# A change to a kernel

A Trainium2 kernel in Tile. Each change is traced through the code before it is run; then its result is given, and at the end why.

## The inputs

From the reference program:

~~~python
D_MODEL = 1024
BATCH = 1
SEQ = 512
DEPTH = 1
CHUNK = 64
MAX_STREAM_CHUNKS = 64
POOL_WINDOWS = (2, 4, 8, 16)
POOL_GROUPS = len(POOL_WINDOWS)
D_POOL = D_MODEL // 2
POOL_GW = D_POOL // POOL_GROUPS
D_CONV = D_MODEL // 2
CONV_WIDTH = 31
N_HEADS = 8
QK_NOPE = 64
QK_ROPE = 32
V_HEAD = 64
Q_LORA = 384
KV_LORA = 256
ROPE_THETA = 10000.0
Q_BLOCK = 128
N_BRANCH = 3
OFF_CONV = D_POOL
OFF_Q = OFF_CONV + 2 * D_CONV
OFF_KV = OFF_Q + Q_LORA
OFF_KR = OFF_KV + KV_LORA
OFF_GATE = OFF_KR + QK_ROPE
D_IN = OFF_GATE + N_BRANCH * D_MODEL
IN_SPLITS = (OFF_CONV, OFF_Q, OFF_KV, OFF_KR, OFF_GATE)
N_EXPERTS = 16
N_GROUPS = 4
EXPERTS_PER_GROUP = N_EXPERTS // N_GROUPS
TOPK_GROUPS = 1
TOP_K = 2
D_EXPERT = 512
MOE_BLOCK = 128
D_PLE = 256
DEEPNORM_ALPHA = (2 * DEPTH) ** 0.25
DEEPNORM_BETA = (8 * DEPTH) ** -0.25
LN_EPS = 1e-5
RMS_EPS = 1e-6
kernel_name = 'hybrid_pool_conv_mla_moe_deepnorm'
~~~

The reference program's inputs, by name, type and shape:

~~~text
x: float32 [1, 512, 1024]
p: float32 [1, 1, 512, 256]
positions: int32 [1, 512]
ln_in_g: float32 [1024]
ln_in_b: float32 [1024]
w_in: float32 [1, 1024, 5280]
b_gate: float32 [1, 3, 1024]
pool_w: float32 [1, 4, 128, 128]
pool_scale: float32 [1, 512]
pool_proj: float32 [1, 512, 1024]
conv_dw: float32 [1, 31, 512]
conv_b: float32 [1, 512]
conv_ln_g: float32 [1, 512]
conv_ln_b: float32 [1, 512]
conv_proj: float32 [1, 512, 1024]
q_norm_g: float32 [1, 384]
w_uq: float32 [1, 384, 768]
kv_norm_g: float32 [1, 256]
w_ukv: float32 [1, 256, 1024]
mla_proj: float32 [1, 512, 1024]
w_out: float32 [1, 1024, 1024]
ln1_g: float32 [1, 1024]
ln1_b: float32 [1, 1024]
w_router: float32 [1024, 16]
router_bias: float32 [16]
exp_w_up: float32 [1, 16, 1024, 1024]
exp_w_down: float32 [1, 16, 512, 1024]
ple_proj: float32 [1, 256, 1024]
ple_gate: float32 [1, 1024, 1024]
ln2_g: float32 [1, 1024]
ln2_b: float32 [1, 1024]
~~~

## The kernel

This version passes the check below. Parts that the changes do not touch are left out, as marked.

~~~python
import itertools
import math
from contextlib import ExitStack
import concourse.bass as bass
import concourse.tile as tile
from concourse import mybir
from concourse._compat import with_exitstack
from concourse.masks import make_identity
F32 = mybir.dt.float32
F32R = mybir.dt.float32r
BF = mybir.dt.bfloat16
I32 = mybir.dt.int32
AF = mybir.ActivationFunctionType
OP = mybir.AluOpType
AX = mybir.AxisListType
PSUM = bass.MemoryType.PSUM
DRAM = bass.MemoryType.DRAM
P = 128
T = 512
D = 1024
KD = D // P
NT = T // P
NH = 8
E = 16
F = 512
CW = 31
ALPHA = 2.0 ** 0.25
LN_EPS = 1e-5
RMS_EPS = 1e-6
OFF_CONV = 512
OFF_Q = 1536
OFF_GATE = 2208
D_IN = 5280
SCALE = 96 ** -0.5
NEG = -1e30
PLO = (0, 240, 502, 764, 1024)
NU = 12
NV = 11
NR = 8
NS = 6
NX = 3
PLE_AT = (1, 3)
NR3 = 7
def sl(i, n=P):
    return slice(i * n, (i + 1) * n)
@with_exitstack
def trunk_kernel(ctx: ExitStack, tc: tile.TileContext, a, out, dbg=None):
    nc = tc.nc
    dbg = dbg or {}
    def pool(stack, name, side="left", **kw):
        return stack.enter_context(tc.tile_pool(name=name, bufs=1, side=side, reuse_waits="tile", **kw))
    const = pool(ctx, "const")
    small = pool(ctx, "small")
    ring = pool(ctx, "ring")
    psum = pool(ctx, "psum", space=PSUM)
    dram = pool(ctx, "dram", space=DRAM)
    mix, mrg, late, late2 = ExitStack(), ExitStack(), ExitStack(), ExitStack()
    pers = pool(ctx, "pers")
    gen = pool(mix, "gen")
    right = pool(mrg, "right", side="right")
    h_d = dram.tile([T, D], F32, name="h_d")
    h1_d = dram.tile([T, D], F32, name="h1_d")
    mg_d = dram.tile([D, T], F32, name="mg_d")
    th_d = dram.tile([D, T], F32, name="th_d")
    acc_d = dram.tile([T + P, D], F32, name="acc_d")
    def unit(name, shape, dt=F32R):
        return gen.tile([P] + list(shape), dt, name=name, tag="u", bufs=NU)
    def punit(name, shape, dt=F32R):
        return pers.tile([P] + list(shape), dt, name=name, tag="v", bufs=NV)
    def runit(name, shape, dt=F32R):
        return right.tile([P] + list(shape), dt, name=name, tag="r", bufs=NR)
    def wide(name, n=T, dt=F32):
        return gen.tile([P, n], dt, name=name, tag="s", bufs=NS)
    def keep2k(name, n=T, dt=F32):
        return gen.tile([P, n], dt, name=name, tag="zc", bufs=6)
    def tiny(name, n, bufs=3, dt=F32):
        return small.tile([P, n], dt, name=name, bufs=bufs)
    def acc(name):
        return psum.tile([P, 512], F32, name=name, tag="acc", bufs=4)
    def trp(name, dt=F32):
        return psum.tile([P, 512], dt, name=name, tag="tr", bufs=2)
    def rows(v, i0, n):
        return bass.AP(tensor=v.tensor, offset=v.offset + i0 * P, ap=[[P, n], [1, P]])
    def bcast(v, off, n):
        return bass.AP(tensor=v.tensor, offset=v.offset + off, ap=[[0, P], [1, n]])
    def tok(v, tt, n, w):
        return bass.AP(tensor=v.tensor, offset=v.offset + tt * P * w, ap=[[w, P], [1, n]])
    def wsrc(v, off, ld, nk, ncol):
        return bass.AP(tensor=v.tensor, offset=v.offset + off, ap=[[ld, P], [P * ld, nk], [1, ncol]])
    def split(raw, hi, lo, scale=None):
        if scale is None:
            nc.scalar.activation(hi, raw, AF.Copy)
            nc.vector.tensor_tensor(out=lo, in0=raw, in1=hi.bitcast(F32), op=OP.subtract)
        else:
            nc.scalar.activation(hi, raw, AF.Copy, scale=scale)
            nc.vector.scalar_tensor_tensor(out=lo, in0=raw, scalar=scale, in1=hi.bitcast(F32),
                                           op0=OP.mult, op1=OP.subtract)
    def mm3(o, lhs, rhs, first, last):
        nc.tensor.matmul(o, lhs[0], rhs[0], start=first, stop=False)
        nc.tensor.matmul(o, lhs[0], rhs[1], start=False, stop=False)
        nc.tensor.matmul(o, lhs[1], rhs[0], start=False, stop=last)
    ALL = slice(None)
    def pair(hl, *idx):
        return hl[0][idx], hl[1][idx]
    chunks = []
    ready = {}
    def want(key, name, off, ld, nk, ncol, alloc=None, gains=None):
        chunks.append((key, name, off, ld, nk, ncol, alloc, gains))
    def ring_hl(nk, ncol):
        return [ring.tile([P, nk, ncol], F32R, name=n, tag=n, bufs=3) for n in ("whi", "wlo")]
    raws = []
    raw_limit = [0]
    emitted = [0]
    def raw_tile(key, shape):
        if key[0] in ("wo", "pg", "pp"):
            return punit("raw", shape, F32)
        return gen.tile([P] + shape, F32, name="raw", tag="raw", bufs=3)
    def emit_raw():
        key, name, off, ld, nk, ncol = chunks[len(raws)][:6]
        if key[:2] == ("pg", 0):
            raw = punit("raw", [nk, E + ncol], F32)
            nc.sync.dma_start(raw[:, :, :E], wsrc(a["w_router"], key[2] * 4 * P * E, E, nk, E))
            nc.sync.dma_start(raw[:, :, E:], wsrc(a[name], off, ld, nk, ncol))
        else:
            raw = raw_tile(key, [nk, ncol])
            nc.sync.dma_start(raw, wsrc(a[name], off, ld, nk, ncol))
        raws.append(raw)
    def emit_chunk():
        i = emitted[0]
        emitted[0] += 1
        key, alloc, gains = chunks[i][0], chunks[i][6], chunks[i][7]
        while len(raws) <= i:
            emit_raw()
        raw = raws[i]
        nk, ncol = raw.shape[1:]
        hl = (alloc or ring_hl)(nk, ncol)
        if gains is None:
            split(raw, hl[0], hl[1])
        else:
            for k in range(nk):
                split(raw[:, k, :], hl[0][:, k, :], hl[1][:, k, :], vcol(*gains[k]))
        ready[key] = hl
    def take(key, ahead=2):
        i = next(i for i, c in enumerate(chunks) if c[0] == key)
        while emitted[0] < min(i + 1 + ahead, len(chunks)):
            emit_chunk()
        while len(raws) < min(i + 4, raw_limit[0]):
            emit_raw()
        return ready.pop(key)
    def junk(n):
        return gen.tile([P, D], BF, name="jk", tag="fa", bufs=1)[:, :n]
# ... lines 152 to 165 left out
    def layer_norm(x, g, b):
        nm, rs = layer_stats(x, D)
        nc.vector.scalar_tensor_tensor(out=x, in0=x, scalar=nm, in1=g, op0=OP.add, op1=OP.mult)
        nc.vector.scalar_tensor_tensor(out=x, in0=x, scalar=rs, in1=b, op0=OP.mult, op1=OP.add)
    def load_gb(g, b, alloc):
        r = []
        for n, v in (("lng", g), ("lnb", b)):
            t = alloc(n, [D], F32)
            nc.sync.dma_start(t, bcast(v, 0, D))
            r.append(t)
        return r
    def dump(name, tt, src):
        if name in dbg:
            nc.gpsimd.dma_start(dbg[name][sl(tt), :], src)
    xt = []
    def load_x(tt):
        x = punit("xt", [D], F32)
        nc.sync.dma_start(x, tok(a["x"], tt, D, D))
        xt.append(x)
    load_x(0)
    gb_in = load_gb(a["ln_in_g"], a["ln_in_b"], punit)
    for tt in range(1, NT):
        load_x(tt)
    ident = const.tile([P, P], F32, name="ident")
    make_identity(nc, ident)
    mhalf = const.tile([P, 8], F32, name="mhalf")
    nc.vector.memset(mhalf, -0.5)
    vr = gen.tile([64, P], F32, name="vr", tag="s", bufs=NS)
# ... lines 194 to 201 left out
    dwr = gen.tile([32, 512], F32, name="dwr", tag="s", bufs=NS)
    nc.scalar.dma_start(dwr[:CW, :], bass.AP(tensor=a["conv_dw"].tensor, offset=a["conv_dw"].offset,
                                              ap=[[512, CW], [1, 512]]))
    pos_i = small.tile([P, NT], I32, name="pos_i", bufs=1)
    nc.scalar.dma_start(pos_i, bass.AP(tensor=a["positions"].tensor, offset=a["positions"].offset,
                                       ap=[[1, P], [P, NT]]))
    for m in range(4):
        want(("ca", m), "w_in", OFF_CONV + P * m, D_IN, KD, P)
        want(("cg", m), "w_in", OFF_CONV + 512 + P * m, D_IN, KD, P)
    for q in range(4):
        want(("lq", q), "w_in", OFF_Q + 2 * q * P * D_IN, D_IN, 2, 384,
             alloc=lambda nk, nc_: [punit(f"wlq{s}", [nk, nc_]) for s in range(2)])
    for q in range(3):
        want(("lk", q), "w_in", OFF_Q + 384 + 3 * q * P * D_IN, D_IN, min(3, KD - 3 * q), 288,
             alloc=lambda nk, nc_: [runit(f"wlk{s}", [nk, nc_]) for s in range(2)])
    for m in range(4):
        want(("pu", m), "w_in", P * m, D_IN, KD, P)
    def want_qkv(hf):
        want(("uq", hf, 0), "w_uq", 384 * hf, 768, 2, 384, gains=[("q_norm_g", 0), ("q_norm_g", 1)])
        want(("uq", hf, 1), "w_uq", 384 * hf + 2 * P * 768, 768, 1, 384, gains=[("q_norm_g", 2)])
        want(("ukv", hf), "w_ukv", 512 * hf, D, 2, 512, gains=[("kv_norm_g", 0), ("kv_norm_g", 1)])
    def want_gates(br, proj):
        for m in range(KD):
            want(("gl", br, m), "w_in", OFF_GATE + br * D + P * m, D_IN, KD, P)
            if proj and m % 2 == 0:
                want(("pj", br, m // 2), proj, P * m, D, 4, 256)
# ... lines 228 to 232 left out
    want_gates(2, "mla_proj")
    for m in range(0, KD, 2):
        want(("pj", 1, m // 2), "conv_proj", P * m, D, 4, 256)
    for n in range(2):
        for q in range(4):
            want(("wo", n, q), "w_out", 2 * q * P * D + 512 * n, D, 2, 512,
                 alloc=(lambda nk, nc_: [res.tile([P, nk, nc_], F32R, name=f"wres{s}", bufs=1) for s in range(2)])
                 if (n, q) == (1, 3) else None)
    for q in range(4):
        if q == 2:
# ... lines 243 to 246 left out
    def new_T(name, alloc):
        return [[alloc(f"{name}{s}{q}", [2, T]) for q in range(KD // 2)] for s in range(2)]
    def kT_of(hl, k, cols):
        return hl[0][k // 2][:, k % 2, cols], hl[1][k // 2][:, k % 2, cols]
    def transpose_split(src, tt, hl):
        for q in range(4):
            pp = trp("tp")
            for k in range(2):
                nc.tensor.transpose(pp[:, sl(k)], src[:, sl(2 * q + k)], ident)
            split(pp[:, :256].rearrange("p (k c) -> p k c", k=2), hl[0][q][:, :, sl(tt)], hl[1][q][:, :, sl(tt)])
    hT = new_T("hT", unit)
    for tt in range(NT):
# ... lines 259 to 262 left out
    def w_in_tile(o, w, cols=ALL):
        for k in range(KD):
            mm3(o[:, cols], pair(w, ALL, k, ALL), kT_of(hT, k, cols), k == 0, k == KD - 1)
    vec = const.tile([P, nvec], F32, name="vec")
    pv = trp("pv")
    nc.tensor.transpose(pv[:, :nvec], vr[:nvec, :], ident[:nvec, :nvec])
    nc.vector.tensor_copy(vec, pv[:, :nvec])
    vhalf = const.tile([P, nvec], F32, name="vhalf")
    nc.vector.tensor_scalar(vhalf, vec, 0.5, None, op0=OP.mult)
    dw = const.tile([P, 4, 32], F32, name="dw")
# ... lines 273 to 277 left out
    def vcol(name, i, half=False):
        c = vo[name] + i
        return (vhalf if half else vec)[:, c:c + 1]
    zs = [keep2k(f"z{m}", CW - 1 + T) for m in range(4)]
    for z in zs:
# ... lines 283 to 289 left out
    def conv_tile(key):
        if key in first:
            return first[key][0]
        ps = acc("c1")
        w_in_tile(ps, take(key))
        return ps
    for m in range(4):
        pa = conv_tile(("ca", m))
        pg = conv_tile(("cg", m))
        th = wide("th")
        nc.scalar.activation(th, pg, AF.Tanh, scale=0.5)
        nc.vector.scalar_tensor_tensor(out=zs[m][:, CW - 1:], in0=th, scalar=1.0, in1=pa, op0=OP.add, op1=OP.mult)
    cvs = [None] * 4
    def taps():
        for m0 in (0, 2):
            for i in range(CW):
                for m in (m0, m0 + 1):
                    z = zs[m]
                    if i == 0:
                        cvs[m] = keep2k(f"cv{m}")
                        nc.vector.tensor_scalar(cvs[m], z[:, 0:T], dw[:, m, 0:1], vcol("conv_b", m),
                                                op0=OP.mult, op1=OP.add)
                    else:
                        nc.vector.scalar_tensor_tensor(out=cvs[m], in0=z[:, i:i + T], scalar=dw[:, m, i:i + 1],
                                                       in1=cvs[m], op0=OP.mult, op1=OP.add)
                    yield
    tap_it = taps()
    def tap(n):
        for _ in range(n):
            next(tap_it, None)
    def conv_norm():
        nrm = []
        for tt in range(NT):
# ... lines 323 to 327 left out
            nc.vector.tensor_tensor(out=nb, in0=nm, in1=rs, op=OP.mult)
            n = wide("cnrm")
            nc.scalar.activation(n, pp, AF.Identity, scale=rs, bias=nb)
            nrm.append(n)
        hl = [[unit(f"cvh{s}{q}", [2, T]) for q in range(2)] for s in range(2)]
        for m in range(4):
            pp = trp("cb")
            for tt in range(NT):
                nc.tensor.transpose(pp[:, sl(tt)], nrm[tt][:, sl(m)], ident)
            th = wide("th")
            nc.scalar.activation(th, pp, AF.Tanh, scale=vcol("conv_ln_g", m, True), bias=vcol("conv_ln_b", m, True))
            uh = wide("uh")
            nc.scalar.activation(uh, pp, AF.Identity, scale=vcol("conv_ln_g", m, True),
                                 bias=vcol("conv_ln_b", m, True))
# ... lines 342 to 344 left out
    posf = const.tile([P, NT], F32, name="posf")
    nc.vector.tensor_copy(posf, pos_i)
    invf = const.tile([P, 16], F32, name="invf")
    for j in range(16):
        nc.gpsimd.memset(invf[:, j:j + 1], float(10000.0 ** (-j / 16.0)))
    ang = const.tile([P, NT, 16], F32, name="ang")
    for tt in range(NT):
        nc.vector.tensor_scalar(ang[:, tt, :], invf, posf[:, tt:tt + 1], None, op0=OP.mult)
    cs = const.tile([P, 2, NT, 16], F32, name="cs")
# ... lines 354 to 357 left out
    for s, (turn, lag) in enumerate(((0.25, 0.5 * math.pi), (0.0, 0.0))):
        kk = small.tile([P, NT, 16], F32, name="kk", bufs=2)
        nc.vector.tensor_scalar(kk, ang, 1.0 / (2.0 * math.pi), turn, op0=OP.mult, op1=OP.add)
        nc.vector.tensor_scalar(kk, kk, magic, magic, op0=OP.add, op1=OP.subtract)
        rr = small.tile([P, NT, 16], F32, name="rr", bufs=2)
# ... lines 363 to 369 left out
    cos2 = const.tile([P, NT, 2, 16], F32, name="cos2")
    sin2 = const.tile([P, NT, 2, 16], F32, name="sin2")
# ... lines 372 to 375 left out
    def rope(o, x, tt, n):
        c = cos2[:, tt:tt + 1]
        s = sin2[:, tt:tt + 1]
        if n > 1:
            c = c.to_broadcast([P, n, 2, 16])
            s = s.to_broadcast([P, n, 2, 16])
        ta = small.tile([P, n, 2, 16], F32, name="ropea", tag=f"ropea{n}", bufs=2)
        tb = small.tile([P, n, 2, 16], F32, name="ropeb", tag=f"ropeb{n}", bufs=2)
        nc.vector.tensor_tensor(out=ta, in0=x, in1=c, op=OP.mult)
        nc.vector.tensor_tensor(out=tb, in0=x, in1=s, op=OP.mult)
        nc.vector.tensor_tensor(out=o[:, :, 0, :], in0=ta[:, :, 0, :], in1=tb[:, :, 1, :], op=OP.add)
        nc.vector.tensor_tensor(out=o[:, :, 1, :], in0=ta[:, :, 1, :], in1=tb[:, :, 0, :], op=OP.add)
    rcnt = const.tile([P, 16], F32, name="rcnt")
# ... lines 389 to 392 left out
    wlk = [take(("lk", q)) for q in range(3)]
    cT = [(unit if k < 4 else punit)(f"cT{k}", [2, T]) for k in range(5)]
    krot = const.tile([P, NT, 1, 2, 16], F32, name="krot")
    for tt in range(NT):
        pq = acc("pq")
        pk = acc("pk")
        for k in range(KD):
            mm3(pq[:, :384], kT_of(hT, k, sl(tt)), pair(wlq[k // 2], ALL, k % 2, ALL), k == 0, k == KD - 1)
        for k in range(KD):
            mm3(pk[:, :288], kT_of(hT, k, sl(tt)), pair(wlk[k // 3], ALL, k % 3, ALL), k == 0, k == KD - 1)
        ss = tiny("ss", 2)
        jk = wide("jk")
        nc.scalar.activation(jk[:, :384], pq[:, :384], AF.Square, accum_out=ss[:, 0:1])
        jk = wide("jk")
        nc.scalar.activation(jk[:, :256], pk[:, :256], AF.Square, accum_out=ss[:, 1:2])
        ms = tiny("ms", 2)
# ... lines 409 to 411 left out
        nc.gpsimd.tensor_tensor(out=rr, in0=ms, in1=mhalf[:, :2], op=OP.pow)
        latq = wide("latq", 384)
        nc.scalar.activation(latq, pq[:, :384], AF.Copy, scale=rr[:, 0:1])
        latk = wide("latk", 256)
        nc.scalar.activation(latk, pk[:, :256], AF.Copy, scale=rr[:, 1:2])
        rope(krot[:, tt], pk[:, 256:288].rearrange("p (n s i) -> p n s i", n=1, s=2), tt, 1)
        for k in range(5):
            pp = trp("tl")
            src = latq[:, sl(k)] if k < 3 else latk[:, sl(k - 3)]
            nc.tensor.transpose(pp[:, :P], src, ident)
            split(pp[:, :P], cT[k][:, 0, sl(tt)], cT[k][:, 1, sl(tt)])
    mh = [[runit(f"mx{s}{q}", [2, T]) for q in range(2)] for s in range(2)]
    pm = [[runit(f"pm{s}{q}", [2, T]) for q in range(2)] for s in range(2)]
    def pool_group(ps, g):
        win = 2 << g
        u = wide("pu", 8 + T)
        nc.gpsimd.memset(u[:, :8], 0.0)
        nc.scalar.activation(u[:, 8:], ps, AF.Copy)
        s0 = u
        step = 1
        while step < win:
            s1 = wide("pu2", 8 + T)
            nc.gpsimd.memset(s1[:, :8], 0.0)
            nc.vector.tensor_tensor(out=s1[:, 8:], in0=s0[:, 8:], in1=s0[:, 8 - step:8 + T - step], op=OP.add)
            s0 = s1
            step *= 2
        mx = wide("mixed")
        nc.vector.scalar_tensor_tensor(out=mx, in0=s0[:, 8:], scalar=1.0 / win, in1=u[:, 8:],
                                       op0=OP.mult, op1=OP.subtract)
# ... lines 441 to 444 left out
    def pool_map(g):
        ps = acc("pg")
        mm3(ps, pair(pw, ALL, g, ALL), (mh[0][g // 2][:, g % 2, :], mh[1][g // 2][:, g % 2, :]), True, True)
        split(ps, pm[0][g // 2][:, g % 2, :], pm[1][g // 2][:, g % 2, :], vcol("pool_scale", g))
# ... lines 449 to 453 left out
    def qkv(hf):
# ... lines 455 to 458 left out
        for tt in range(NT):
# ... lines 460 to 467 left out
            k3 = pk.rearrange("p (h c) -> p h c", h=4)
            qa = wide("qa", 384).rearrange("p (h c) -> p h c", h=4)
            nc.scalar.activation(qa[:, :, :64], q3[:, :, :64], AF.Copy)
            rope(qa[:, :, 64:].rearrange("p h (s i) -> p h s i", s=2),
                 q3[:, :, 64:].rearrange("p h (s i) -> p h s i", s=2), tt, 4)
            ka = wide("ka", 384).rearrange("p (h c) -> p h c", h=4)
            nc.scalar.activation(ka[:, :, :64], k3[:, :, :64], AF.Copy)
            nc.vector.tensor_copy(ka[:, :, 64:],
# ... lines 476 to 488 left out
    def attend(t, h, qp):
# ... lines 490 to 494 left out
        if j == 0 and qp == 0:
            fas[h // 2] = gen.tile([P, T], F32, name="fa", tag="fa", bufs=1)
        fa = fas[h // 2]
        nk = 2 * qp + 2
        ph = [[gen.tile([P, 2, 256], F32R, name=f"pT{s}", tag="pt", bufs=5) for s in range(2)] for _ in range(qp + 1)]
        for s in range(2):
            nc.gpsimd.memset(ph[qp][s][:, 1, 0:P].bitcast(F32), 0.0)
        for qb in (2 * qp, 2 * qp + 1):
            n = P * (qb + 1)
            nn = max(n, 256)
            ps = psum.tile([P, 512], F32, name="sc", tag="sc", bufs=2)
# ... lines 506 to 511 left out
            nc.vector.tensor_scalar(nb, mx, -SCALE, None, op0=OP.mult)
            pr = wide("pr")
            sm = tiny("sm", 1)
            nc.scalar.activation(pr[:, :n], ps[:, :n], AF.Exp, scale=SCALE, bias=nb, accum_out=sm)
# ... lines 516 to 525 left out
        po = psum.tile([P, 512], F32, name="po", tag="sc", bufs=2)
        for s in range(2):
            for kt in range(nk):
                nc.tensor.matmul(po[:, :256], v_[:, kt, j].rearrange("p s c -> p (s c)"), ph[kt // 2][s][:, kt % 2, :],
                                 start=(s == 0 and kt == 0), stop=(s == 1 and kt == nk - 1))
        tm = wide("tm", 256)
        nc.scalar.activation(tm[pb:pb + 64], po[64:128, :256], AF.Copy)
        nc.vector.tensor_tensor(out=fa[pb:pb + 64, sl(qp, 256)], in0=po[0:64, :256], in1=tm[pb:pb + 64], op=OP.add)
# ... lines 534 to 539 left out
    def gate(br, m):
        ps = acc("gl")
        w_in_tile(ps, take(("gl", br, m)))
        th = wide("th")
        nc.scalar.activation(th, ps, AF.Tanh, scale=0.5, bias=vcol("b_gate", br * KD + m, True))
        return th
    wp = {}
    def project(br, m, src, th, part):
        if m % 2 == 0:
            wp[br] = take(("pj", br, m // 2))
        py = acc("y")
        for k in range(4):
            mm3(py, pair(wp[br], ALL, k, sl(m % 2)), (src(0, k), src(1, k)), k == 0, k == 3)
        nc.vector.scalar_tensor_tensor(out=th, in0=th, scalar=1.0, in1=py, op0=OP.add, op1=OP.mult)
        if part:
            pt_ = wide("part")
            nc.gpsimd.dma_start(pt_, mg_d[sl(m), :])
            nc.vector.tensor_tensor(out=th, in0=th, in1=pt_, op=OP.add)
    t0 = qkv(0)
    pw = take(("pw",), 0)
    for g in range(4):
        pool_map(g)
    for m in range(KD):
        th = gate(0, m)
        project(0, m, lambda s, k: pm[s][k // 2][:, k % 2, :], th, False)
# ... lines 565 to 567 left out
    t1 = qkv(1)
    for m in range(KD):
        th = gate(1, m)
        nc.gpsimd.dma_start(th_d[sl(m), :], th)
        attend(t1, 4 + m // 2, m % 2)
        tap(5)
    for m in range(KD):
        th = gate(2, m)
        project(2, m, lambda s, k: att[k // 2][s][:, k % 2, :], th, True)
# ... lines 577 to 580 left out
    mT = new_T("mT", runit)
    for m in range(KD):
        th = wide("thc")
        nc.gpsimd.dma_start(th, th_d[sl(m), :])
        project(1, m, lambda s, k: cvh[s][k // 2][:, k % 2, :], th, True)
# ... lines 586 to 590 left out
    moe = pool(ctx, "moe")
    lateA = pool(late, "lateA")
    res = pool(late2, "res")
    def lunit(name, shape, dt=F32R):
        return lateA.tile([P] + list(shape), dt, name=name, bufs=1)
    def wide(name, n=T, dt=F32):
        return moe.tile([P, n], dt, name=name, tag="s", bufs=4)
    def junk(n):
        return moe.tile([P, D], BF, name="jk", tag="s", bufs=4)[:, :n]
    def rt(n, *s, dt=F32):
        return moe.tile([P] + list(s), dt, name=n, bufs=1)
    zr = wide("zr")
    nc.gpsimd.memset(zr, 0.0)
    for n in range(2):
        nc.gpsimd.dma_start(acc_d[T:T + P, sl(n, 512)], zr)
    gb1 = load_gb(a["ln1_g"], a["ln1_b"], lambda n, s_, dt: res.tile([P] + s_, dt, name=n, bufs=1))
    h1T = new_T("h1T", lunit)
    h1 = []
    for tt in range(NT):
        h1.append(res.tile([P, D], F32, name=f"h1{tt}", bufs=1))
        nc.gpsimd.dma_start(h1[tt], h_d[sl(tt), :])
    pT = [lunit(f"pT{s}", [2, T]) for s in range(2)]
    pt = [wide(f"pt{j}").rearrange("p (t c) -> p t c", t=2) for j in range(2)]
    for j in range(2):
        nc.sync.dma_start(pt[j], bass.AP(tensor=a["p"].tensor, offset=a["p"].offset + j * 2 * P * 256,
# ... lines 616 to 633 left out
    def w_out_tiles(n, q, tt, w):
        for k in range(2):
            mm3(ps[n, tt], kT_of(mT, 2 * q + k, sl(tt)), pair(w, ALL, k, ALL), q == 0 and k == 0, q == 3 and k == 1)
    def w_out_done(n, tt):
        hr = h1[tt][:, sl(n, 512)]
        nc.vector.scalar_tensor_tensor(out=hr, in0=hr, scalar=ALPHA, in1=ps[n, tt], op0=OP.mult, op1=OP.add)
    for tt in range(NT):
# ... lines 641 to 643 left out
        for tt in range(NT):
            w_out_tiles(0, q, tt, w)
    for tt in range(NT):
# ... lines 647 to 649 left out
        for tt in range(NT):
# ... lines 651 to 655 left out
    def norm1(tt):
        ps[1, tt] = acc("wo")
        for q in range(4):
            w_out_tiles(1, q, tt, w2[q])
        w_out_done(1, tt)
        layer_norm(h1[tt], *gb1)
        nc.gpsimd.dma_start(h1_d[sl(tt), :], h1[tt])
        dump("h1", tt, h1[tt])
    norm1(0)
    for tt in range(1, NT):
# ... lines 666 to 669 left out
    def ple_store():
        for tt, q, th in ples:
            nc.gpsimd.dma_start(acc_d[sl(tt), PLO[q]:PLO[q + 1]], th, accum_op=OP.add)
        ples.clear()
    def ple(q):
        c0 = E if q == 0 else 0
        n = PLO[q + 1] - PLO[q]
        w = [take(("pg", q, j), 0) for j in range(2)]
        wp = take(("pp", q), 0)
        for tt in range(NT):
            if q == 0 and tt == 2:
                transpose_split(h1[3], 3, h1T)
                mrg.close()
            ps = acc("plg")[:, :c0 + n]
            for k in range(KD):
                mm3(ps, kT_of(h1T, k, sl(tt)), pair(w[k // 4], ALL, k % 4, ALL), k == 0, k == KD - 1)
            if q == 0:
                nc.scalar.activation(aff[:, tt, :], ps[:, :E], AF.Tanh, scale=0.5)
            th = wide("th", n)
            nc.scalar.activation(th, ps[:, c0:], AF.Tanh, scale=0.5)
            pe = psum.tile([P, 512], F32, name="pe", tag="sc", bufs=2)[:, :n]
            for k in range(2):
                mm3(pe, (pT[0][:, k, sl(tt)], pT[1][:, k, sl(tt)]), pair(wp, ALL, k, ALL), k == 0, k == 1)
            nc.vector.scalar_tensor_tensor(out=th, in0=th, scalar=1.0, in1=pe, op0=OP.add, op1=OP.mult)
            ples.append((tt, q, th))
    ple(0)
    for tt in range(NT):
        nc.scalar.activation(h1[tt], h1[tt], AF.Copy, scale=ALPHA)
        nc.gpsimd.dma_start(acc_d[sl(tt), :], h1[tt])
    late2.close()
    moer = pool(ctx, "moer", side="right")
    nc.vector.tensor_scalar(aff, aff, 1.0, 0.5, op0=OP.add, op1=OP.mult)
    sel = rt("sel", NT, E)
    nc.vector.tensor_tensor(out=sel, in0=aff, in1=rbias[:, None, :].to_broadcast([P, NT, E]), op=OP.add)
    s4 = sel.rearrange("p t (g e) -> p (t g) e", e=4)
    pr6 = rt("pr6", NT * 4, 6)
    nc.vector.tensor_tensor(out=pr6[:, :, 0:3], in0=s4[:, :, 0:3], in1=s4[:, :, 1:4], op=OP.add)
    nc.vector.tensor_tensor(out=pr6[:, :, 3:5], in0=s4[:, :, 0:2], in1=s4[:, :, 2:4], op=OP.add)
    nc.vector.tensor_tensor(out=pr6[:, :, 5:6], in0=s4[:, :, 0:1], in1=s4[:, :, 3:4], op=OP.add)
    gs = rt("gs", NT, 4)
    nc.vector.tensor_reduce(out=gs.rearrange("p t g -> p (t g)"), in_=pr6, axis=AX.X, op=OP.max)
    def first_max(v, n, name, o=None):
        mx = rt(name + "m", NT)
        nc.vector.tensor_reduce(out=mx, in_=v, axis=AX.X, op=OP.max)
        if o is None:
            o = rt(name, NT, n)
        nc.vector.tensor_tensor(out=o, in0=v, in1=mx[:, :, None].to_broadcast([P, NT, n]), op=OP.is_equal)
        nc.vector.tensor_tensor(out=o, in0=o, in1=desc[:, None, :n].to_broadcast([P, NT, n]), op=OP.mult)
        nc.vector.tensor_reduce(out=mx, in_=o, axis=AX.X, op=OP.max)
        nc.vector.tensor_tensor(out=o, in0=desc[:, None, :n].to_broadcast([P, NT, n]),
                                in1=mx[:, :, None].to_broadcast([P, NT, n]), op=OP.is_equal)
        return o
    keep = first_max(gs, 4, "keep")
    selm = rt("selm", NT, E)
    sm4 = selm.rearrange("p t (g e) -> p (t g) e", e=4)
    def per_expert(v):
        return v.rearrange("p t g -> p (t g)")[:, :, None].to_broadcast([P, NT * 4, 4])
    nc.vector.tensor_tensor(out=sm4, in0=s4, in1=per_expert(keep), op=OP.mult)
    off = rt("off", NT, 4)
    nc.vector.tensor_scalar(off, keep, 1.0, 1e30, op0=OP.subtract, op1=OP.mult)
    nc.vector.tensor_tensor(out=sm4, in0=sm4, in1=per_expert(off), op=OP.add)
    rv = [rt(f"rv{c}", NT, 3, E) for c in range(2)]
    oh = [rv[c][:, :, 2, :] for c in range(2)]
    first_max(selm, E, "oh0", oh[0])
    selm2 = rt("selm2", NT, E)
    nc.vector.scalar_tensor_tensor(out=selm2, in0=oh[0], scalar=-2e30, in1=selm, op0=OP.mult, op1=OP.add)
    first_max(selm2, E, "oh1", oh[1])
    ohb = rt("ohb", NT, E, dt=BF)
    nc.vector.tensor_tensor(out=ohb, in0=oh[0], in1=oh[1], op=OP.add)
    pps = trp("pos")
    for tt in range(NT):
        o = pps[:, sl(tt, E)]
        for t2 in range(tt + 1):
            nc.tensor.matmul(o, tri if t2 == tt else ones, ohb[:, t2, :], start=t2 == 0, stop=t2 == tt)
    wts = rt("wts", NT, 2)
    tmpa = rt("tmpa", NT, E)
    for c in range(2):
        nc.vector.tensor_tensor(out=tmpa, in0=aff, in1=oh[c], op=OP.mult)
        nc.vector.tensor_reduce(out=wts[:, :, c], in_=tmpa, axis=AX.X, op=OP.add)
    wsum = rt("wsum", NT)
    nc.vector.tensor_reduce(out=wsum, in_=wts, axis=AX.X, op=OP.add)
    nc.vector.reciprocal(wsum, wsum)
    nc.vector.tensor_tensor(out=wts, in0=wts, in1=wsum[:, :, None].to_broadcast([P, NT, 2]), op=OP.mult)
    for c in range(2):
        nc.vector.tensor_tensor(out=rv[c][:, :, 0, :], in0=oh[c], in1=tokid[:, :, None].to_broadcast([P, NT, E]),
                                op=OP.mult)
        nc.vector.tensor_tensor(out=rv[c][:, :, 1, :], in0=oh[c], in1=wts[:, :, c:c + 1].to_broadcast([P, NT, E]),
                                op=OP.mult)
    pos = rt("pos", NT, E)
    nc.vector.tensor_copy(pos.rearrange("p t e -> p (t e)"), pps[:, :NT * E])
    pk_ = rt("pk", NT, 2)
    tmp = rt("tmpw", NT, E)
    pslot = trp("slot")
    avs = []
    for c in range(2):
        nc.vector.tensor_tensor(out=tmp, in0=pos, in1=oh[c], op=OP.mult)
        nc.vector.tensor_reduce(out=pk_[:, :, c], in_=tmp, axis=AX.X, op=OP.add)
        av = wide("av").rearrange("p (t s) -> p t s", t=NT)
        nc.vector.tensor_tensor(out=av, in0=slotf[:, None, :].to_broadcast([P, NT, P]),
                                in1=pk_[:, :, c:c + 1].to_broadcast([P, NT, P]), op=OP.is_equal)
        for tt in range(NT):
            nc.tensor.matmul(pslot[:, :48], av[:, tt, :], rv[c][:, tt].rearrange("p a e -> p (a e)"),
                             start=(c == 0 and tt == 0), stop=(c == 1 and tt == NT - 1))
    gidx = rt("gidx", E, dt=I32)
    nc.vector.tensor_scalar(gidx, pslot[:, :E], float(T), None, op0=OP.add)
    sv = rt("sv", 3, E)
    nc.vector.tensor_copy(sv.rearrange("p a e -> p (a e)"), pslot[:, :48])
    sif = rt("sif", E)
    nc.vector.tensor_scalar(sif, sv[:, 2, :], -1.0, 1.0, op0=OP.mult, op1=OP.add)
    nc.vector.scalar_tensor_tensor(out=sif, in0=sif, scalar=trash, in1=sv[:, 0, :], op0=OP.mult, op1=OP.add)
    sidx = rt("sidx", E, dt=I32)
    nc.vector.tensor_scalar(sidx, sif, float(T), None, op0=OP.add)
    pcn = trp("cnt")
    for tt in range(NT):
        nc.tensor.matmul(pcn[:, :E], ones, ohb[:, tt, :], start=tt == 0, stop=tt == NT - 1)
    over = rt("over", E)
    nc.vector.tensor_scalar(over, pcn[:, :E], 128.0, None, op0=OP.is_gt)
    for j in (2, 3):
        nc.vector.scalar_tensor_tensor(out=over, in0=pcn[:, :E], scalar=128.0 * j, in1=over, op0=OP.is_gt, op1=OP.add)
    nov = rt("nov", 1)
    nc.vector.tensor_reduce(out=nov, in_=over, axis=AX.X, op=OP.add)
    novi = rt("novi", 1, dt=I32)
    nc.vector.tensor_copy(novi, nov)
    xgs = [moer.tile([P, D], F32, name=f"xg{i}", bufs=1) for i in range(2)]
    for x in xgs:
        nc.gpsimd.memset(x, 0.0)
    xg_next = itertools.cycle(xgs)
    def gather(si):
        xg = next(xg_next)
        nc.gpsimd.indirect_dma_start(out=xg, out_offset=None, in_=h1_d[:, :],
                                     in_offset=bass.IndirectOffsetOnAxis(ap=si, axis=0),
                                     bounds_check=T - 1, oob_is_err=False)
        return xg
    def flip(xg):
        xe = [moer.tile([P, KD, P], F32R, name=f"xe{s}", bufs=2) for s in range(2)]
        for q in range(2):
            pp = trp("tx")
            for k in range(4):
                nc.tensor.transpose(pp[:, sl(k)], xg[:, sl(4 * q + k)], ident)
            split(pp.rearrange("p (k c) -> p k c", k=4), xe[0][:, sl(q, 4), :], xe[1][:, sl(q, 4), :])
        return xe
    def up_proj(xe, w_up, up, count):
        for _ in range(count):
            k, n, w = next(w_up)
            mm3(up[n], pair(xe, ALL, k, ALL), w, k == 0, k == KD - 1)
    def up_start(e, xe):
        up = [acc("up") for _ in range(2)]
        w_up = stream(a["exp_w_up"], e * D * D, KD)
        up_proj(xe, w_up, up, KD)
        return up, w_up, xe
    def glu(up):
        s = wide("s")
        nc.scalar.activation(s, up[0], AF.Silu)
        nc.vector.tensor_tensor(out=s, in0=s, in1=up[1], op=OP.mult)
        return s
    def down_proj(s, w_dn):
        pp = trp("ta")
        for k in range(4):
            nc.tensor.transpose(pp[:, sl(k)], s[:, sl(k)], ident)
        ae = [moer.tile([P, 4, P], F32R, name=f"ae{s_}", bufs=1) for s_ in range(2)]
        split(pp.rearrange("p (k c) -> p k c", k=4), ae[0], ae[1])
        dn = [psum.tile([P, 512], F32, name="dn", tag="sc", bufs=2) for _ in range(2)]
        for k, n, w in w_dn:
            mm3(dn[n], pair(ae, ALL, k, ALL), w, k == 0, k == 3)
        return dn
    def scatter(dn, wt, si):
        yb = moer.tile([P, D], F32, name="yb", bufs=2)
        for n in range(2):
            nc.scalar.activation(yb[:, sl(n, 512)], dn[n], AF.Copy, scale=wt)
        nc.gpsimd.indirect_dma_start(out=acc_d[:, :], out_offset=bass.IndirectOffsetOnAxis(ap=si, axis=0),
                                     in_=yb, in_offset=None, compute_op=OP.add)
    counth = [0]
    raw_slots = [(pers, "v", NV), (moe, "mr2", 2), (moer, "mr3", 1)]
    raw_turn = []
    def mraw_tile(shape):
        if not raw_turn:
            raw_turn.extend(r for r in raw_slots for _ in range(r[2]))
        pl, tag, n = raw_turn.pop(0)
        return pl.tile([P] + shape, F32, name="mraw", tag=tag, bufs=n)
    def moe_hl():
        i = counth[0] % (3 + NX)
        counth[0] += 1
        if i < 3:
            return ring_hl(2, 512)
        return [moer.tile([P, 2, 512], F32R, name=n, bufs=NX) for n in ("xhi", "xlo")]
    def stream(v, off, nk):
        for n in range(2):
            for q in range(nk // 2):
                raw = mraw_tile([2, 512])
                nc.sync.dma_start(raw, wsrc(v, off + 2 * q * P * D + 512 * n, D, 2, 512))
                hl = moe_hl()
                split(raw, hl[0], hl[1])
                for k in range(2):
                    yield 2 * q + k, n, pair(hl, ALL, k, ALL)
    def row_stream(v, base, nk):
        for k in range(nk):
            raw = mraw_tile([2, 512])
            ix = small.tile([P, 1], I32, name="ix", bufs=4)
            nc.vector.tensor_scalar(ix, base, float(k * P), None, op0=OP.add)
            nc.gpsimd.indirect_dma_start(out=raw.rearrange("p n c -> p (n c)"), out_offset=None,
                                         in_=v.rearrange("l e k n -> (l e k) n"),
                                         in_offset=bass.IndirectOffsetOnAxis(ap=ix, axis=0))
            hl = moe_hl()
            split(raw, hl[0], hl[1])
            for n in range(2):
                yield k, n, pair(hl, ALL, n, ALL)
    def extra_block(i, cum, cume, eid, lane):
        def st(n, *s, dt=F32):
            return moe.tile([P] + list(s), dt, name=n, tag="x" + n, bufs=1)
        es = st("es", E)
        nc.vector.tensor_scalar(es, cum, float(i), None, op0=OP.is_le)
        le = st("le", E)
        nc.vector.tensor_scalar(le, cume, float(i), None, op0=OP.is_gt)
        nc.vector.tensor_tensor(out=es, in0=es, in1=le, op=OP.mult)
        eb = st("eb", 2, E)
        nc.vector.tensor_tensor(out=eb[:, 0, :], in0=es, in1=eid, op=OP.mult)
        nc.vector.tensor_scalar(eb[:, 1, :], cum, -1.0, float(i + 1), op0=OP.mult, op1=OP.add)
        nc.vector.tensor_tensor(out=eb[:, 1, :], in0=eb[:, 1, :], in1=es, op=OP.mult)
        er = st("er", 2)
        nc.vector.tensor_reduce(out=er, in_=eb, axis=AX.X, op=OP.add)
        shift = st("shift", 1)
        nc.vector.tensor_scalar(shift, er[:, 1:2], float(P), None, op0=OP.mult)
        pslot = trp("slot")
        for c in range(2):
            for tt in range(NT):
                hit = st("hit", E)
                nc.vector.tensor_tensor(out=hit, in0=oh[c][:, tt, :], in1=es, op=OP.mult)
                rv = st("rvx", 3)
                nc.vector.tensor_reduce(out=rv[:, 2:3], in_=hit, axis=AX.X, op=OP.add)
                nc.vector.tensor_tensor(out=rv[:, 0:1], in0=rv[:, 2:3], in1=tokid[:, tt:tt + 1], op=OP.mult)
                nc.vector.tensor_tensor(out=rv[:, 1:2], in0=rv[:, 2:3], in1=wts[:, tt, c:c + 1], op=OP.mult)
                sp = st("sp", 1)
                nc.vector.tensor_tensor(out=sp, in0=pk_[:, tt, c:c + 1], in1=shift, op=OP.subtract)
                av = wide("av", P)
                nc.vector.tensor_scalar(av, slotf, sp, None, op0=OP.is_equal)
                nc.tensor.matmul(pslot[:, :3], av, rv, start=(c == 0 and tt == 0), stop=(c == 1 and tt == NT - 1))
        sx = st("sx", 3)
        nc.vector.tensor_copy(sx, pslot[:, :3])
        sf = st("sf", 1)
        nc.vector.tensor_scalar(sf, sx[:, 2:3], -1.0, 1.0, op0=OP.mult, op1=OP.add)
        nc.vector.scalar_tensor_tensor(out=sf, in0=sf, scalar=trash, in1=sx[:, 0:1], op0=OP.mult, op1=OP.add)
        si = st("si", 1, dt=I32)
        nc.vector.tensor_scalar(si, sf, float(T), None, op0=OP.add)
        bu = st("bu", 1)
        nc.vector.tensor_scalar(bu, er[:, 0:1], float(D), lane, op0=OP.mult, op1=OP.add)
        bd = st("bd", 1)
        nc.vector.tensor_scalar(bd, er[:, 0:1], float(F), lane, op0=OP.mult, op1=OP.add)
        up = [acc("up") for _ in range(2)]
        up_proj(flip(gather(si)), row_stream(a["exp_w_up"], bu, KD), up, 2 * KD)
        scatter(down_proj(glu(up), row_stream(a["exp_w_down"], bd, 4)), sx[:, 1:2], si)
    def overflow():
        n_extra = nc.values_load(novi[0:1, 0:1], min_val=0, max_val=7)
        with tc.If(n_extra > 0):
            eid = rt("eid", E)
            nc.gpsimd.iota(eid, pattern=[[1, E]], base=0, channel_multiplier=0, allow_small_or_imprecise_dtypes=True)
            lane = rt("lane", 1)
            nc.gpsimd.iota(lane, pattern=[[0, 1]], base=0, channel_multiplier=1, allow_small_or_imprecise_dtypes=True)
            cume = rt("cume", E)
            nc.vector.tensor_copy(cume[:, 0:1], over[:, 0:1])
            for j in range(1, E):
                nc.vector.tensor_tensor(out=cume[:, j:j + 1], in0=cume[:, j - 1:j], in1=over[:, j:j + 1], op=OP.add)
            cum = rt("cum", E)
            nc.vector.tensor_tensor(out=cum, in0=cume, in1=over, op=OP.subtract)
            for i in range(7):
                extra_block(i, cum, cume, eid, lane)
    fin = []
    def final_loads():
        for tt in range(NT):
            fin.append(mraw_tile([D]))
            nc.sync.dma_start(fin[tt], acc_d[sl(tt), :])
    xg = [gather(gidx[:, e:e + 1]) for e in range(2)]
    ple(1)
    ple_store()
    cur = up_start(0, flip(xg[0]))
    for e in range(E):
        up, w_up, xe = cur
        if e + 2 < E:
            xg.append(gather(gidx[:, e + 2:e + 3]))
        if e + 1 < E:
            xe2 = flip(xg[e + 1])
        up_proj(xe, w_up, up, KD)
        s = glu(up)
        if e + 1 < E:
            cur = up_start(e + 1, xe2)
        dn = down_proj(s, stream(a["exp_w_down"], e * F * D, 4))
        if e + 1 < E:
            scatter(dn, sv[:, 1, e:e + 1], sidx[:, e:e + 1])
        if e in PLE_AT:
            ple(2 + PLE_AT.index(e))
            ple_store()
        if e == E - 2:
            pass
            final_loads()
        if e == PLE_AT[1]:
            late.close()
            lateB = pool(ctx, "lateB")
            raw_slots.append((lateB, "mr4", NR3))
            toks = wide("toks")
            nc.gpsimd.iota(toks, pattern=[[1, T]], base=-T, channel_multiplier=0,
                           allow_small_or_imprecise_dtypes=True)
            last_hit = lateB.tile([P, T], F32R, name="last_hit", bufs=1)
            nc.vector.tensor_scalar(last_hit, toks, sv[:, 0, E - 1:E], None, op0=OP.is_equal)
            gb2 = load_gb(a["ln2_g"], a["ln2_b"], lambda n, s_, dt: lateB.tile([P] + s_, dt, name=n, bufs=1))
    wl = sv[:, 1, E - 1:E]
    yl = [moer.tile([P, 2, 512], F32R, name=f"yl{s_}", tag=f"xe{s_}", bufs=2) for s_ in range(2)]
    for n in range(2):
        nc.scalar.activation(yl[0][:, n, :], dn[n], AF.Copy, scale=wl)
        nc.vector.scalar_tensor_tensor(out=yl[1][:, n, :], in0=dn[n], scalar=wl, in1=yl[0][:, n, :].bitcast(F32),
                                       op0=OP.mult, op1=OP.subtract)
    for tt in range(NT):
        r = fin[tt]
        s1 = tiny("s1h", 2)
        for n in range(2):
            po = acc("fin")
            for s_ in range(2):
                nc.tensor.matmul(po, last_hit[:, sl(tt)], yl[s_][:, n, :], start=s_ == 0, stop=s_ == 1)
            nc.vector.scalar_tensor_tensor(out=r[:, sl(n, 512)], in0=po, scalar=1.0, in1=r[:, sl(n, 512)],
                                           op0=OP.mult, op1=OP.add, accum_out=s1[:, n:n + 1])
        nm = tiny("nm", 1)
        nc.vector.tensor_scalar(nm, s1[:, 0:1], s1[:, 1:2], -1.0 / D, op0=OP.add, op1=OP.mult)
        s2 = tiny("s2", 1)
        jk = junk(D)
        nc.scalar.activation(jk, r, AF.Square, bias=nm, accum_out=s2)
        ve = tiny("ve", 1)
        nc.vector.tensor_scalar(ve, s2, 1.0 / D, LN_EPS, op0=OP.mult, op1=OP.add)
        rs = tiny("rs", 1)
        nc.gpsimd.tensor_tensor(out=rs, in0=ve, in1=mhalf[:, :1], op=OP.pow)
        nc.vector.scalar_tensor_tensor(out=r, in0=r, scalar=nm, in1=gb2[0], op0=OP.add, op1=OP.mult)
        nc.vector.scalar_tensor_tensor(out=r, in0=r, scalar=rs, in1=gb2[1], op0=OP.mult, op1=OP.add)
        nc.sync.dma_start(out[sl(tt), :], r)
_INS = ['x', 'p', 'positions', 'ln_in_g', 'ln_in_b', 'w_in', 'b_gate', 'pool_w', 'pool_scale', 'pool_proj',
        'conv_dw', 'conv_b', 'conv_ln_g', 'conv_ln_b', 'conv_proj', 'q_norm_g', 'w_uq', 'kv_norm_g', 'w_ukv',
        'mla_proj', 'w_out', 'ln1_g', 'ln1_b', 'w_router', 'router_bias', 'exp_w_up', 'exp_w_down', 'ple_proj',
        'ple_gate', 'ln2_g', 'ln2_b']
def kernel(**inputs):
    import numpy as np
    import concourse.bacc as bacc
    from concourse.bass_utils import run_bass_kernel_spmd
    nc = bacc.Bacc("TRN2", target_bir_lowering=False, num_devices=1)
    arrays, aps = {}, {}
    for name in _INS:
        v = np.ascontiguousarray(inputs[name])
        arrays[f"in_{name}_dram"] = v
        aps[name] = nc.dram_tensor(f"in_{name}_dram", v.shape, mybir.dt.from_np(v.dtype), kind="ExternalInput").ap()
    out = nc.dram_tensor("out_0_dram", (1, T, D), F32, kind="ExternalOutput").ap()
    with tile.TileContext(nc) as tc:
        trunk_kernel(tc, aps, out.rearrange("b t d -> (b t) d"))
    r = run_bass_kernel_spmd(nc, [arrays], core_ids=[0])
    return r.results[0]["out_0_dram"]
~~~

## The check

Each version is built for the chip and then run in the instruction-level simulator with its race detector on. The run must end, and the outputs must be finite and agree with the reference within bounds. A version can fail by a data race, a semaphore race, a deadlock, NaN or inf, wrong values, a read of memory that it has not written, or a refusal by the build. The simulator fills memory that was never written with NaN and refuses most reads of bytes that still belong to an earlier tile. Tile gives a tile its slot at its first write; tiles of one tag take their slots in the order in which the code first writes them, while other ready work may be reordered; a deadlock over slots is found when the kernel is built.

## Change 1, to the kernel above

~~~diff
--- before.py
+++ after.py
@@ -949,17 +949,20 @@
             xe2 = flip(xg[e + 1])
         up_proj(xe, w_up, up, KD)
         s = glu(up)
+        if e == E - 2:
+            overflow()
         if e + 1 < E:
             cur = up_start(e + 1, xe2)
         dn = down_proj(s, stream(a["exp_w_down"], e * F * D, 4))
-        if e + 1 < E:
+        if e + 1 == E:
+            final_loads()
+        else:
             scatter(dn, sv[:, 1, e:e + 1], sidx[:, e:e + 1])
         if e in PLE_AT:
             ple(2 + PLE_AT.index(e))
             ple_store()
         if e == E - 2:
             pass
-            final_loads()
         if e == PLE_AT[1]:
             late.close()
             lateB = pool(ctx, "lateB")
~~~

### Trace

1. Hunks in order.
   - At e = 14, `overflow()` now runs after `s = glu(up)` and before `cur = up_start(15, xe2)`. It touches, among others, tags "s", "xe0/xe1", "up" (acc), "tr", "sc", the mraw tags, "ix", `x...` scratch, `xgs` and `acc_d`.
   - `final_loads()` leaves the e = 14 tail and becomes the e = 15 branch opposite `scatter`. It touches `fin`, four mraw tiles and `acc_d`.
   - The old `if e == E - 2:` keeps only `pass`.

2. Does the scatter condition change? For e = 0..14, `e + 1 == E` is false and the else arm scatters, as `e + 1 < E` did. At e = 15 the loads run instead. Fifteen scatters remain, and expert 15 is still added through `last_hit` and `yl`.

3. Is `fin` filled in time and with complete rows? The tail reads `r = fin[tt]` after the loop, and the four appends occur at e = 15. The loads follow scatter(14) and all three ple_store calls (before the loop and at e = 1 and 3), so the accesses to `acc_d` are tracked in that order. Rows from any extra block are also accumulated before the loads. The output is `out`, not `acc_d`.

4. mraw slots: from e = 3 the turn list is 11 + 2 + 1 + 7 = 21 tiles. `final_loads` previously took four before the last seven or eight raws; now it takes four after the last down stream's four. Nothing allocates mraw afterwards. Each fin tile is [P, 1024] fp32, the same 4 KiB as [2, 512].

5. New names in `overflow`: `novi`, `over`, `oh`, `pk_`, `wts` are written before the expert loop. `rt("eid")`, `lane`, `cume` and `cum` are written inside the If before being read. `cume[:, 0:1]` is copied first, then columns 1..15 follow. `trash`, `slotf` and `tokid` are made in omitted lines, but the printed routing code already uses them.

6. Is a tile held across the If? The If is one scheduling unit. Three matter at e = 14.
   - `s` holds one of four "s" slots, since `down_proj` transposes it later, and its "ta" tile follows the If's "tr" tiles.
   - xe2 (expert 15) holds one of two "xe" slots per split.
   - `up` of expert 14 is finished by `glu`, so all four acc slots can return.

7. Can the extra blocks run on what remains? Each block makes eight `av` tiles and one `s`, each read soon after it is written; three "s" slots serve them. Each block makes one xe pair: block 0 takes the free slot, block 3 reuses it once block 2's matmuls end, block 6 likewise. This rests on slots coming from a free pool. Under strict rotation block 1 would want xe2's slot, which only the later `up_start(15)` releases, and that would be a cycle. Allocation is described as from a free pool, so no cycle is shown.

8. PSUM: per block, `pslot` is read into `sx` before the `flip` tiles need much; "tr" has two. "up" takes two of four, with none held by expert 15 because its `up_start` now follows. "dn" takes both "sc" slots; dn of expert 13 was read by its scatter and dn of 14 does not exist yet. No hold is left there.

9. Streams: `w_up` of expert 14 has yielded 8 + 8 = 16 pairs, so every raw and split is consumed. `row_stream` yields 8 × 2 = 16 for up, matching `2 * KD`, and 4 × 2 = 8 for down. Both weights have 1024 columns, matching [2, 512].

10. Gather buffers: the two `xgs` cycle, and experts 14 and 15 were flipped before the If. The extra blocks overwrite them with no later outside reader. Gather indices at T or above are skipped through `bounds_check`; both buffers were memset. Empty slots have weight 0 and scatter to rows T.., inside T + P.

11. Legality: gpsimd work is iota, indirect DMA and SBUF operands only; PSUM is read by vector and scalar. `pslot[:, :3]` is an fp32 matmul inside one bank. `values_load` reads `novi`, an int32 tile. If the branch is not taken, later code reads nothing written only inside it.

12. Space: the new scratch is about seventeen small tags, roughly 1 KiB, plus four `ix` tiles. Pool totals cannot be formed with lines left out.

13. The riskiest access is the second extra block's xe allocation with xe2 held; the free-pool allocation and the remaining slot close it. A deadlock over held slots at the If is the leading residual, with space next. The forecast is a pass.

Verdict before the run: it passes the check (chance of passing: 66 in 100).

### Result

The version deadlocked.

~~~text
DeadlockException: Deadlock detected!
Tile av_8353 (needed by I-8307, BassTileConditionalBlock from kernel.py::922) is waiting for a slot of tag 's' of pool 'moe' (bufs=4); only 1 of that tag's slots is held (by s_8290), but this control-flow block can't start until as many are free as its body uses.
If the tiles on a line above must be live at the same time, raise bufs= for their tag or give some of them another tag.
  line 1018, in kernel: with tile.TileContext(nc) as tc:
~~~

## Trying a fix

The message says the If cannot start: its body uses all 4 slots of tag `s`, and `s_8290` holds 1. At e = 14, `s = glu(up)` takes that slot and only `down_proj`, placed after the added `overflow()`, reads it out. Each extra block makes eight `av` tiles and one GLU tile, so the body cycles all 4. The same slip stands at `xe0`/`xe1` (bufs=2): the body flips seven times while `xe2` waits for `up_start(15)`. The repair here empties both tags before the If. `overflow()` therefore follows `down_proj` and `scatter` of expert 14, ahead of `up_start(15)`. Expert 15 must also be gathered and flipped afterwards, since the extra gathers overwrite both `xgs` buffers. More slots would spend space.

~~~diff
--- before.py
+++ after.py
@@ -944,13 +944,11 @@
     for e in range(E):
         up, w_up, xe = cur
-        if e + 2 < E:
+        if e + 2 < E - 1:
             xg.append(gather(gidx[:, e + 2:e + 3]))
-        if e + 1 < E:
+        if e + 1 < E - 1:
             xe2 = flip(xg[e + 1])
         up_proj(xe, w_up, up, KD)
         s = glu(up)
-        if e == E - 2:
-            overflow()
-        if e + 1 < E:
+        if e + 1 < E - 1:
             cur = up_start(e + 1, xe2)
         dn = down_proj(s, stream(a["exp_w_down"], e * F * D, 4))
@@ -963,5 +961,7 @@
             ple_store()
         if e == E - 2:
-            pass
+            overflow()
+            xg.append(gather(gidx[:, E - 1:E]))
+            cur = up_start(E - 1, flip(xg[E - 1]))
         if e == PLE_AT[1]:
             late.close()
~~~

Before the If, expert 14 has consumed its `s`, `xe`, `up`, `ae` and `dn` tiles and its weights; expert 15 has allocated nothing. Every shared tag can therefore empty. The list `xg` has 15 entries when the last is appended, so index 15 is right, and `final_loads()` still follows every scatter. No tile or slot is added. What remains is a fault the deadlock hid inside the conditional body, or space in pools whose totals rest partly on left-out lines. Chance of passing: 85 in 100.

The patched version passed the check.

The pass confirms that the block starts once `s` and the `xe` pair are released first; the patched version was not run on a chip. It cures the fault for the check. No run tested the `xe` hold alone, nor whether more slots would let the block start. The message gives `bufs=4`, not "all 4 slots" as the body's use. Given up are the early gather, flip and `up_start` of expert 15 ahead of `down_proj` of 14.

## Why change 1 failed

By the message's rule, a control-flow block that first writes all the tiles it uses of a tag starts only when that tag has as many free slots as the body uses. A tile written before the block and still held when it is to start lowers the number of free slots for the whole block. The reads of `s` cannot come first: they are transposes into the "ta" tile of tag "tr", whose first write follows those of the body's "tr" tiles, and Tile schedules the If as one unit. The kernel that passed first defines `overflow` but never calls it, so its code had no such block to start.

On a chip. The build stops while the instructions are being ordered, so no program exists and nothing reaches a chip.

The trace in hindsight. Step 7 went wrong. Step 6 had already noted that "The If is one scheduling unit" and that `s` stays held, yet step 7 said "three "s" slots serve them", recycling slots inside the block as in straight code. Whether the block may start at all with one slot held was not tested. Counting `wide("av", P)` and `wide("s")` over `for i in range(7)` gives 63 tiles on a tag with `bufs=4`, while `down_proj(s, ...)` stands after the call.

The same step closed the 'xe' tags in the same manner: seven pairs on two slots each, with `xe2` held past `up_start(e + 1, xe2)`, until `up_proj(xe, w_up, up, KD)` at e = 15 has read it for the second half of the stream. Step 7's claim that `up_start(15)` alone releases it was false, and with one free slot block 1, not block 3, would be the first to reuse it. By the message's rule that hold would likely block the start too, though the message names only 's'. The patched version flips expert 15 only after the block.

Step 13 therefore named the right risk but rested on the faulty closure. In step 4, "seven or eight" raws should be eight: four up and four down.

To carry over. When a call that opens a conditional block is added, list each tile written before it that the body does not use and whose last read must stay after it, and compare the slots left in its tag with the number of that tag's slots that the body uses. That number is at most `bufs`, however many tiles the body makes: the patched version passes with 63 tiles on the four slots of "s". By this message, slots recycled inside the body do not let it start with fewer free.
